# A change to a kernel

A Trainium2 kernel in raw Bass. Each change is traced through the code before it is run; then its result is given, and at the end why.

## The inputs

From the reference program:

~~~python
D_MODEL = 1024
BATCH = 1
SEQ = 256
DEPTH = 2
DEC_BATCH = 8
DEC_SEQ = 4
PAST_LEN = 256
PAGE_SIZE = 128
HEAD_DIM = 64
H_A = 8
H_B = 8
MIX_W_EVEN = (H_A + H_B) * HEAD_DIM
DIL_PATTERNS = ((128, 1), (512, 4), (2048, 16))
WINDOW_MAX = 2048
DIL_Q_BLOCK = 64
SB_Q_BLOCK = 128
SB_BIAS_INIT = -6.0
H_C = 4
DK_C = 128
DV_C = 128
H_D = 16
P_D = 64
N_D = 64
G_D = 4
D_INNER_D = H_D * P_D
CONV_W = 4
CONV_DIM = D_INNER_D + 2 * G_D * N_D
MIX_W_ODD = H_C * DV_C + D_INNER_D
IN_W_ODD = 2 * H_C * DK_C + 2 * H_C * DV_C + D_INNER_D + CONV_DIM + H_D
CHUNK = 64
D_FF = 2816
N_EXPERTS = 8
TOP_K = 2
D_FF_E = 3584
N_EVEN = (DEPTH + 1) // 2
N_ODD = DEPTH // 2
EPS = 1e-6
kernel_name = 'hybrid_dilated_stickbreak_hgrn2_mamba2_step'
~~~

The reference program's inputs, by name, type and shape:

~~~text
x_prompt: float32 [1, 256, 1024]
x_sample: float32 [8, 4, 1024]
cache_win_k: float32 [8, 1, 256, 8, 64]
cache_win_v: float32 [8, 1, 256, 8, 64]
cache_sb_k: float32 [20, 1, 128, 8, 64]
cache_sb_v: float32 [20, 1, 128, 8, 64]
page_table: int32 [8, 2]
state_hgrn: float32 [8, 1, 4, 128, 128]
state_ssm: float32 [8, 1, 16, 64, 64]
state_conv: float32 [8, 1, 3, 1536]
norm_mix_even: float32 [1, 1024]
w_in_even: float32 [1, 1024, 3072]
w_out_even: float32 [1, 1024, 1024]
sb_bias: float32 [1, 8]
norm_ffn_even: float32 [1, 1024]
w1_ffn: float32 [1, 1024, 2816]
w3_ffn: float32 [1, 1024, 2816]
w2_ffn: float32 [1, 2816, 1024]
norm_mix_odd: float32 [1, 1024]
w_in_odd: float32 [1, 1024, 4624]
hgrn_lb_logits: float32 [2, 512]
hgrn_gain: float32 [1, 512]
conv_w: float32 [1, 4, 1536]
conv_b: float32 [1, 1536]
dt_bias: float32 [1, 16]
a_log: float32 [1, 16]
d_skip: float32 [1, 16]
ssm_gain: float32 [1, 1024]
w_out_odd: float32 [1, 1536, 1024]
norm_ffn_odd: float32 [1, 1024]
w_router: float32 [1, 1024, 8]
we1: float32 [1, 8, 1024, 3584]
we3: float32 [1, 8, 1024, 3584]
we2: float32 [1, 8, 3584, 1024]
norm_final: float32 [1024]
~~~

## The kernel

This version passes the check below. Parts that the changes do not touch are left out, as marked.

~~~python
from contextlib import ExitStack
import concourse.bass as bass
import numpy as np
from concourse import mybir
F32 = mybir.dt.float32
F32R = mybir.dt.float32r
I32 = mybir.dt.int32
ALU = mybir.AluOpType
ACT = mybir.ActivationFunctionType
AX = mybir.AxisListType.X
P = 128
D = 1024
DC = D // P
TP = 256
NB, NT = 8, 4
TS = NB * NT
T = TP + TS
TILES = ((0, P), (P, P), (TP, TS))
# ... lines 19 to 27 left out
NE = 8
FE = 3584
FEC = FE // P
EPS = 1e-6
# ... lines 32 to 35 left out
CAP = 96
# ... lines 37 to 48 left out
VEC = {"norm_mix_even": 0, "norm_ffn_even": 8, "norm_mix_odd": 16, "norm_ffn_odd": 24, "norm_final": 32,
# ... lines 50 to 127 left out
    at, out = 0, {}
# ... lines 129 to 135 left out
    def up(self, by=1):
        self.total += by
        return self.sem, by
    def at(self, n):
        assert self.base + n > 0
        return self.sem, self.base + n
    def all(self):
        return self.sem, self.total
class Kernel:
# ... lines 145 to 150 left out
        self.ps = ctx.enter_context(nc.psum_tensor("ps", [P, 8, 512], F32))
# ... lines 152 to 158 left out
    def sb(self, ctx, name, shape, dt=F32):
        return ctx.enter_context(self.nc.sbuf_tensor(name, shape, dt))
# ... lines 161 to 171 left out
    def count(self, name):
        if name not in self.counts:
            self.counts[name] = Count(self.ctx.enter_context(self.nc.semaphore(name)))
        return self.counts[name]
# ... lines 176 to 179 left out
    def warm(self, pe, bank, times):
        for _ in range(times):
            pe.matmul(self.ps[:, bank, 0:T], self.const("ident"), self.ones_wide[:, :], start=True, stop=True)
    def const(self, name):
        a, b = self.core_at[name]
        return self.core[:, a:b]
# ... lines 186 to 200 left out
    def slot(self, n, how, width):
# ... lines 202 to 204 left out
        if how == "rows":
            return flat[:, 0:width * D].rearrange("p (k n) -> p k n", k=width)
        return flat.rearrange("p (k w n) -> p k w n", k=DC, w=2)
    def stream(self, sp, upto):
        for n in range(self.issued, min(upto, len(self.blocks))):
# ... lines 210 to 214 left out
            if how == "pair":
                for w, name in enumerate(("w1_ffn", "w3_ffn")):
# ... lines 217 to 220 left out
            self.landed[n] = loaded.sem, loaded.total
            self.issued = n + 1
    def arrived(self, n):
        return self.landed[n]
def stage_load(k, bias, bias8, pages):
    nc, ins = k.nc, k.ins
    START = k.core_at["ones"][1]
    assert k.core_at["ident"] == (0, P) and START == 2 * P
    with ExitStack() as s:
        tok = k.sb(s, "tok", [P, 3, D])
# ... lines 231 to 237 stand in the diff
                sp.dma_start(k.core[:, 0:START], ins["core_tables"][:, 0:START]).then_inc(*const_in.up(16))
                sp.dma_start(tok[:, 0:2, :], ins["x_prompt"][0].rearrange("(t p) d -> p t d", p=P)).then_inc(*x_in.up(16))
                sp.dma_start(tok[0:TS, 2, :], ins["x_sample"].rearrange("b t d -> (b t) d")).then_inc(*x_in.up(16))
                k.stream(sp, 1)
                sp.dma_start(k.core[:, START:], ins["core_tables"][:, START:]).then_inc(*k.count("tables_in").up(16))
                sp.dma_start(k.attn[:, :], ins["attn_tables"]).then_inc(*k.count("tables_in").up(16))
                sp.dma_start(pages[:, :], ins["page_table"].rearrange("b j -> (b j)").unsqueeze(0)).then_inc(*k.count("pages_in").up(16))
                sp.dma_start(bias8[:, :], ins["sb_bias"].rearrange("a h -> h a")).then_inc(*k.count("bias_in").up(16))
                sp.dma_start(bias[:, :], ins["sb_bias"].broadcast_to([P, 8])).then_inc(*k.count("bias_in").up(16))
            @block.scalar
# ... lines 248 to 256 stand in the diff
                for _ in range(WARM):
                    pe.matmul(k.ps[:, 6, 0:T], k.ones_wide[:, 0:P], k.ones_wide[:, :], start=True, stop=True)
                pe.wait_ge(*const_in.at(16))
# ... lines 260 to 267 stand in the diff
                        mm = pe.transpose(k.ps[:, 1 + c % 4, a:a + n], tok[0:n, i, P * c:P * c + P], ident[0:n, 0:n])
# ... lines 269 to 284 stand in the diff
    def square(self, act, c):
        act.activation(self.k.act[:, c, :], self.k.residual[:, c, :], ACT.Square).then_inc(*self.squared.up())
    def sum(self, pe, c):
        pe.wait_ge(*self.squared.at(c + 1))
        pe.matmul(self.k.ps[:, 0, 0:T], self.k.const("ones"), self.k.act[:, c, :], start=c == 0, stop=c == DC - 1)
    def sums(self, pe):
        for c in range(DC):
            self.sum(pe, c)
# ... lines 293 to 298 stand in the diff
    def roots(self, act, split=None):
# ... lines 300 to 309 stand in the diff
                    split.round_pieces(act, c)
                act.wait_ge(*self.normed.at(c + 1))
                act.copy(self.parts[0][:, c, :], self.k.act[:, c, :]).then_inc(*self.rounded.up())
    def apply(self, dve):
        k, parts = self.k, self.parts
# ... lines 315 to 322 stand in the diff
                                     ALU.mult, ALU.mult).then_inc(*self.normed.up())
            if parts and c >= 1:
                take_rest(c - 1)
        if parts:
            take_rest(DC - 1)
    def await_chunk(self, pe, c):
        pe.wait_ge(*(self.rest if self.parts else self.normed).at(c + 1))
def parts_of(k, s, tag, chunks):
    return [k.sb(s, f"x{n}{tag}", [P, chunks, T], F32R) for n in ("_hi", "_lo")]
class Joined:
# ... lines 333 to 349 left out
        at = slice(2 * n, 2 * n + 2)
# ... lines 351 to 356 left out
class GroupNorm:
    def __init__(self, k, x, rs):
        self.k, self.x, self.rs = k, x, rs
        self.rooted, self.scaled = k.count("root"), k.count("out")
    def roots(self, act):
        act.activation(self.rs, self.rs, ACT.Ln).then_inc(*self.rooted.up())
        act.wait_ge(*self.rooted.at(1))
        act.activation(self.rs, self.rs, ACT.Exp, scale=-0.5).then_inc(*self.rooted.up())
    def scale(self, dve, j):
# ... lines 366 to 368 left out
class Split:
# ... lines 370 to 377 left out
    def start(self):
        for h, (n, _, _, _) in enumerate(self.halves):
# ... lines 380 to 391 left out
    def start_products(self, pe, norm, x, tiles, done):
        self.k.warm(pe, 7, 6)
        pe.wait_ge(*norm.mean.at(1))
# ... lines 395 to 414 left out
        n, first, raw, _ = self.halves[h]
# ... lines 416 to 426 left out
    def products(self, pe, out, h, cols, rows, x, first, last, source=None):
# ... lines 428 to 437 left out
def gemm(k, tag, first, widths, x, copy_out, by_vector=False, upto=None, load_more=None, gain=None):
# ... lines 439 to 442 left out
    with ExitStack() as s:
# ... lines 444 to 447 left out
        squares = Squares(k)
# ... lines 449 to 503 left out
class RouterHead:
# ... lines 505 to 513 left out
        self.junk = work[:, 512:1024]
        self.gain, self.gains_in = k.const("head_pair"), k.count("x_in")
        at = k.core_at["ssd_past"][0]
# ... lines 517 to 522 left out
    def load(self, sp):
        k = self.k
        sp.dma_start(self.wr, k.ins["w_router"][0].rearrange("(c p) e -> p c e", p=P)).then_inc(*self.wr_in.up(16))
        sp.dma_start(self.gain, k.ins["norm_ffn_odd"][0].unsqueeze(0).broadcast_to([P, D])).then_inc(*self.gains_in.up(16))
        sp.dma_start(self.last_gain, k.ins["norm_final"].unsqueeze(0).broadcast_to([P, D])).then_inc(*self.gains_in.up(16))
# ... lines 528 to 534 left out
    def weigh(self, dve):
        gain = self.k.vec[:, VEC["norm_ffn_odd"]:VEC["norm_ffn_odd"] + DC].unsqueeze(2).broadcast_to([P, DC, NE])
# ... lines 537 to 539 left out
        dve.tensor_tensor(self.wr, self.wr, gain, ALU.mult).then_inc(*self.weighted.up())
# ... lines 541 to 577 left out
    def square(self, act, i, u):
        n = TILES[i][1]
        return act.activation(self.junk[0:n, :], self.turned_at(i, u), ACT.Square, accum_out=self.sums[0:n, u, i:i + 1])
    def take(self, act):
# ... lines 582 to 585 left out
        squared = self.k.count("squared")
        for u in range(2):
            act.wait_ge(*self.turned.at(u + 1))
            for i in range(3 - u):
                if u or i:
                    act.wait_ge(*squared.at(3 * u + i))
                self.square(act, i, u).then_inc(*squared.up())
# ... lines 593 to 611 left out
def gemm_rows(k, tag, first, total, x, source=None, norm=None, head=None):
# ... lines 613 to 616 left out
    last = len(halves) - 1
    with ExitStack() as s:
# ... lines 619 to 623 left out
        squares = Squares(k)
        with k.stage() as block:
# ... lines 626 to 665 left out
            def _(dve):
# ... lines 667 to 675 left out
                for m in range(DC):
                    dve.wait_ge(*half_done.at(last + m + 1))
# ... lines 678 to 700 left out
def stage_attention(k, qkv, v_tokens, k_tokens, keys, bias, bias8, pages):
# ... lines 702 to 705 left out
    with ExitStack() as s:
# ... lines 707 to 724 left out
        scored, taken, z_ready, exped, shifted, weighed, turned, copied, mixed, out = (k.count(n) for n in (
# ... lines 726 to 732 left out
        vals_in, pages_in, bias_in, biased, zeroed = (k.count(n) for n in ("vals_in", "pages_in", "bias_in", "row_bias", "zeroed"))
# ... lines 734 to 737 left out
        with k.stage() as block:
# ... lines 739 to 778 left out
            def _(pe):
                ident = k.const("ident")
# ... lines 781 to 817 left out
                def mix(i):
# ... lines 819 to 824 left out
                    for kt, j in [(kt, j) for pair in ((0, 2), (1, 3)) for kt in range(t + 1) for j in pair]:
                        h, r = 2 * (4 * m + 2 * g + j % 2) + j // 2, HD * (j // 2)
                        mm = pe.matmul(k.ps[r:r + HD, 4, P * (j % 2):P * (j % 2) + P],
                                       v_tokens[:, kt, HD * h:HD * h + HD], probT[:, kt, j, :], start=kt == 0, stop=kt == t,
                                       skip_group_check=True)
# ... lines 830 to 863 left out
                def mix_s(u):
# ... lines 865 to 868 left out
                    pe.matmul(k.ps[:, 7, :], probTs[0:TS, 2, :], v_tokens[0:TS, 2, at:at + 512], start=True, stop=False,
                              skip_group_check=True)
# ... lines 871 to 1060 left out
            def _(act):
# ... lines 1062 to 1088 left out
                def exps(i):
# ... lines 1090 to 1094 left out
                    if m == 0:
                        if i >= 2:
                            act.wait_ge(*turned.at(i - 1))
                        for j in range(4):
                            ins = act.activation(prob[:, i % 2, j, 0:W], z[:, i % 2, j, 0:W], ACT.Exp, bias=stat[:, i % 2, j:j + 1],
                                                 accum_out=stat[:, i % 2, 4 + j:5 + j])
# ... lines 1101 to 1175 left out
def stage_ffn_up(k, x, hidden_hi, hidden_lo):
    first = 8
    pair_done, gated, made, rounded, rest = (k.count(n) for n in ("pair_done", "gated", "hidden_made", "rounded", "rest"))
# ... lines 1179 to 1242 left out
IN_ODD_ORDER = [m for n in IN_ODD_BLOCKS for m in range(4 * n, min(4 * n + 4, DT + 1))]
IN_ODD_GROUPS = [(p,) if IN_ODD_ORDER[p] == DT else (p, p + 1)
                 for p in [*range(0, CC, 2), CC, *range(CC + 1, DT, 2)]]
def stage_in_odd(k, x, proj, conv_in, conv_in_s, dt, xc, hg, dta, par):
# ... lines 1247 to 1268 left out
    with ExitStack() as s:
# ... lines 1270 to 1274 left out
        with k.stage() as block:
# ... lines 1276 to 1317 left out
            def leave(eng, p):
                bank, m = k.ps[:, p % 7, :], IN_ODD_ORDER[p]
# ... lines 1320 to 1323 left out
                if m < DT:
                    copy(eng, conv_in_s[:, m - X, :, 3:3 + NT], bank[:, TP:T].rearrange("p (b t) -> p b t", t=NT)).then_inc(*placed.up())
# ... lines 1326 to 1328 left out
            def _(act):
# ... lines 1330 to 1332 left out
                def tap(c):
                    act.activation(outs(c), conv_in_s[:, c, :, 0:NT], ACT.Identity, scale=w(0, c), bias=bias(c)).then_inc(*first_tap.up())
                    act.activation(outp(c), conv_in[:, c, 0:TP], ACT.Identity, scale=w(0, c), bias=bias(c)).then_inc(*first_tap.up())
# ... lines 1336 to 1338 left out
                def extra(g):
                    if g == 3:
                        act.wait_ge(*lb_max.at(1))
                        act.activation(lb[:, 4:12], lb[:, 4:12], ACT.Exp).then_inc(*lb_exp.up())
                        act.wait_ge(*par_in.at(48))
                        act.activation(par[:, 3:4], par[:, 1:2], ACT.Exp).then_inc(*a_ready.up())
# ... lines 1345 to 1352 left out
                    if g == 8:
# ... lines 1354 to 1356 left out
                        act.activation(u[:, :], u[:, :], ACT.Ln, bias=1.0).then_inc(*log_ready.up())
                    if g == 9:
                        await_chunks(act, range(F_, F_ + 4))
                        act.activation(keep, f, ACT.Sigmoid, scale=-1.0).then_inc(*sigmoids.up())
                        act.wait_ge(*sigmoids.at(1))
                        act.activation(f, f, ACT.Sigmoid).then_inc(*sigmoids.up())
                    if g == 12:
                        act.wait_ge(*diffed.at(2))
                        act.activation(wend[:, :], wend[:, :], ACT.Exp).then_inc(*ended.up())
                    if g == 13:
                        act.wait_ge(*forget.at(1))
                        act.activation(f, f, ACT.Ln).then_inc(*logged.up())
# ... lines 1369 to 1383 left out
            def _(dve):
# ... lines 1385 to 1400 left out
                def extra(g):
# ... lines 1402 to 1434 left out
                    if g == 15:
# ... lines 1436 to 1440 left out
                        dve.tensor_copy(dta["last"][:, :, 0:3], conv_in[:, :, TP:TP + 3]).then_inc(*dve_step.up())
                        dve.tensor_copy(dta["last"][:, :, 3:27].rearrange("p c (b r) -> p c b r", r=3), conv_in_s[:, :, :, NT:NT + 3])\
# ... lines 1443 to 1460 left out
def stage_hgrn(k, proj, hg, mixed_out, dt, dta, par):
# ... lines 1462 to 1465 left out
    dtt, at_s, last = dta["tok"], dta["tok_s"], dta["last"]
# ... lines 1467 to 1470 left out
    with ExitStack() as s:
# ... lines 1472 to 1489 left out
        n_ = {x: k.count(x) for x in names}
# ... lines 1491 to 1502 left out
        SIDE = (7, 6)
        with k.stage() as block:
            @block.sync
            def _(sp):
# ... lines 1507 to 1520 left out
                for hf in range(2):
                    sp.wait_ge(*n_["state_new"].at(4 * hf + 4))
# ... lines 1523 to 1530 left out
            def _(dve):
# ... lines 1532 to 1542 left out
                def scale(l):
# ... lines 1544 to 1548 left out
                    dve.tensor_tensor(x1, x1, k1, ALU.mult).then_inc(*n_["level_x"].up())
                    dve.tensor_tensor(x2, x2, q2, ALU.mult).then_inc(*n_["level_x"].up())
# ... lines 1551 to 1557 left out
                def add_state(i):
# ... lines 1559 to 1562 left out
                    dve.tensor_tensor(at, at, k.ps[:, SIDE[c % 2], :].rearrange("p (b v) -> p b v", b=4), ALU.add).then_inc(*n_["state_new"].up())
# ... lines 1564 to 1573 left out
                for l in range(7):
# ... lines 1575 to 1577 left out
                    if l == 0:
                        dve.wait_ge(*n_["decays"].at(1))
                        dve.wait_ge(*n_["zeroed"].at(1))
# ... lines 1581 to 1593 left out
                for n, dst in enumerate((prompt_of(rs)[:, 0:512], prompt_of(rs)[:, 512:1024], sample_of(rs))):
                    dve.wait_ge(*n_["sum"].at(n + 1))
                    dve.tensor_scalar(dst, k.ps[:, 3 + n, 0:dst.shape[1]], 1.0 / P, EPS, ALU.mult, ALU.add).then_inc(*n_["mean"].up())
                add_state(6)
                add_state(7)
                dve.wait_ge(*n_["gated"].at(4))
                dve.wait_ge(*n_["root"].at(2))
# ... lines 1601 to 1607 left out
            def _(pool):
                pool.memset(q_own[:, :, :], 0.0).then_inc(*n_["zeroed"].up())
            @block.scalar
            def _(act):
                def level_exp(l):
                    x = X2[l % 2]
                    if levels[l] < 64:
                        act.wait_ge(*n_["diff"].at(2 * l + 2))
                        x = x[:, :, 0:span(levels[l])]
                        act.activation(x, x, ACT.Exp).then_inc(*n_["level_exp"].up())
# ... lines 1618 to 1628 left out
                def scale_state(i):
                    hf, c = i // 4, i % 4
                    for b in range(4 * hf, 4 * hf + 4):
                        last = NT * b + NT - 1
# ... lines 1633 to 1640 left out
                act.activation(eg[:, :, :], g[:, :, TP:T], ACT.Exp).then_inc(*n_["decays"].up())
# ... lines 1642 to 1645 left out
                act.activation(kd[:, :, TP:T], kd[:, :, TP:T], ACT.Exp).then_inc(*n_["exp"].up())
                level_exp(2)
                act.wait_ge(*n_["tokens_copied"].at(3))
                for b in range(NB):
                    ins = act.mul(vbd[:, b, :], vs[:, :], k.const("batch_of")[:, b:b + 1])
                ins.then_inc(*n_["by_sample"].up())
                level_exp(3)
                for c in range(4):
                    act.mul(gate[:, c, :], gate[:, c, :], k.vec[:, 48 + c:49 + c]).then_inc(*n_["gated"].up())
# ... lines 1655 to 1678 left out
                for n, dst in enumerate((prompt_of(sq)[:, 0:512], prompt_of(sq)[:, 512:1024], sample_of(sq))):
                    act.wait_ge(*n_["y_dot"].at(n + 1))
                    act.activation(dst, k.ps[:, n, 0:dst.shape[1]], ACT.Square).then_inc(*n_["sq"].up())
                act.wait_ge(*n_["mean"].at(3))
                act.activation(rs[:, :, :], rs[:, :, :], ACT.Ln).then_inc(*n_["root"].up())
                act.wait_ge(*n_["root"].at(1))
                act.activation(rs[:, :, :], rs[:, :, :], ACT.Exp, scale=-0.5).then_inc(*n_["root"].up())
# ... lines 1686 to 1695 left out
            def _(pe):
                ident = k.const("ident")
                tile = lambda x, c, i: x[:, c, P * i:P * i + P]
                def samples_dot(bank, at, x1, x2):
                    for c in range(4):
                        mm = pe.matmul(k.ps[TS * c:TS * c + TS, bank, at:at + P], x1[:, c, TP:T], x2[:, :, TP:T], start=True, stop=True,
                                       skip_group_check=True)
                    return mm
                def turn_samples(bank, x):
                    for c in range(4):
                        mm = pe.matmul(k.ps[TS * c:TS * c + TS, bank, 0:P], x[:, c, TP:T], ident, start=True, stop=True, skip_group_check=True)
# ... lines 1707 to 1718 stand in the diff
                            continue
                        for i in range(2):
                            mm = pe.matmul(k.ps[:, bank + i, P * c:P * c + P], tile(x, c, i), tile(x, c, i), start=True, stop=True)
                    if H <= 2:
                        mm = samples_dot(bank + 2, 0, x, x)
                    mm.then_inc(*n_["level_dot"].up())
                def state_samples(i):
                    hf, c = i // 4, i % 4
                    if i >= 2:
                        pe.wait_ge(*n_["state_new"].at(i - 1))
                    r = slice(TS * c, TS * c + TS)
                    pe.matmul(k.ps[:, SIDE[c % 2], :], kds[r, :], vbd[r, 4 * hf:4 * hf + 4, :], start=True, stop=True).then_inc(*n_["state_dot"].up())
                for i in range(2):
                    for c in range(4):
                        mm = pe.transpose(k.ps[:, i, P * c:P * c + P], tile(v, c, i), ident)
# ... lines 1734 to 1744 left out
                for b in range(NB):
                    for c in range(4):
                        mm = pe.matmul(k.ps[TS * c:TS * c + TS, 6, 0:P], q_own[:, c, TS * b:TS * b + TS], state[:, b, c, :],
                                       start=b == 0, stop=b == NB - 1, skip_group_check=True)
                mm.then_inc(*n_["inter_dot"].up())
                pe.wait_ge(*n_["kd_done"].at(1))
                for c in range(4):
                    mm = pe.transpose(k.ps[:, 7, P * c:P * c + P], tile(kd, c, 0), ident)
# ... lines 1753 to 1755 left out
                for c in range(4):
                    mm = pe.transpose(k.ps[:, 6, P * c:P * c + P], tile(kd, c, 1), ident)
# ... lines 1758 to 1789 left out
                pe.matmul(k.ps[:, 2, 0:P], from_state[:, :], ident, start=False, stop=True).then_inc(*n_["y_dot"].up())
                sq = X2[0]
                for n, src in enumerate((prompt_of(sq)[:, 0:512], prompt_of(sq)[:, 512:1024], sample_of(sq))):
                    pe.wait_ge(*n_["sq"].at(n + 1))
                    pe.matmul(k.ps[:, 3 + n, 0:src.shape[1]], k.const("ones"), src, start=True, stop=True).then_inc(*n_["sum"].up())
                state_samples(6)
                state_samples(7)
                pe.wait_ge(*n_["mean"].at(3))
                for n in range(3):
                    for c in range(4):
                        mm = pe.transpose(k.ps[0:27, 3 + n, P * c:P * c + P], last[:, 4 * n + c, :], ident)
                    mm.then_inc(*last_turned.up())
                pairs = k.const("head_pair")
                pe.wait_ge(*n_["state_new"].at(7))
                for m, src in enumerate((dta["acum"], dt, dta["wend"])):
                    for i in range(2):
                        pe.transpose(k.ps[:, 7, 48 * i + 16 * m:48 * i + 16 * m + 16], src[:, P * i:P * i + P], ident[0:HM, 0:HM])
                    for w in range(4):
                        pe.matmul(k.ps[TS * w:TS * w + TS, 7, 96 + 16 * m:112 + 16 * m], src[:, TP:T], ident[0:HM, 0:HM], start=True, stop=True,
                                  skip_group_check=True)
# ... lines 1810 to 1817 stand in the diff
    sp.dma_start(dta["rows"][:, n % 2, :, :], rows).then_inc(*landed.up(16))
    dta["rows_in"].append(landed.all())
def stage_ssd(k, proj, xc, dta, mixed_out, source):
    dtt, at_s, rows, rows_s, ebc = (dta[x] for x in ("tok", "tok_s", "rows", "rows_s", "ebc"))
    first_out = 4
    dve_step = k.count("dve_step")
    with ExitStack() as s:
        xt = k.sb(s, "x_tokens", [P, 2, D])
        xs = k.sb(s, "x_samples", [P, 2, 2, P])
        bt = k.sb(s, "b_tokens", [P, 2, 256])
        bs = k.sb(s, "b_samples", [P, 2, 64])
# ... lines 1829 to 1845 left out
        names = ("state_in", "tokens_turned", "cb_dot", "cb_copied", "diff", "exp", "scores", "y_dot", "y_taken",
                 "st_turned", "st_copied", "ebc_exp", "inter_dot", "inter_tok", "inter_taken", "zeroed", "placed", "xw", "by_sample",
                 "state_dot", "state_new", "statep", "stored", "scaled", "sq", "sum", "mean", "root", "out")
        n_ = {x: k.count(x) for x in names}
# ... lines 1850 to 1862 left out
        with k.stage() as block:
            @block.sync
            def _(sp):
# ... lines 1866 to 1872 left out
                for n, (src, dst) in enumerate(zip(parts(state), dram_parts(k.outs[13]))):
                    sp.wait_ge(*n_["state_new"].at(5 + n))
                    sp.dma_start(dst, src).then_inc(*n_["stored"].up(16))
            @block.tensor
            def _(pe):
                ident = k.const("ident")
                def y_prompt(j):
                    m, bank = sc[j % 2], 5 + j % 2
# ... lines 1881 to 1887 left out
                    for u in range(2):
                        mm = pe.matmul(k.ps[half(u), bank, P:TP], xt[:, 1, half(2 * j + u)], m[:, u, TP:TP + P], start=False, stop=True,
                                       skip_group_check=True)
# ... lines 1891 to 1903 left out
                def state_samples(i):
# ... lines 1905 to 1909 left out
                    if i >= 6:
                        pe.wait_ge(*n_["state_new"].at(i - 5))
# ... lines 1912 to 1923 left out
                for j in range(8):
                    mm = pe.matmul(k.ps[quarter(j % 4), 0, P * (j // 4):P * (j // 4) + P], xc[:, j, TP:T], ident, start=True, stop=True,
                                   skip_group_check=True)
                mm.then_inc(*n_["tokens_turned"].up())
                pe.wait_ge(*x_taken.at(2))
                for j in range(8):
                    mm = pe.matmul(k.ps[quarter(j % 4), 1, P * (j // 4):P * (j // 4) + P], xc[:, 8 + j // 4, TP:T], ident, start=True, stop=True,
                                   skip_group_check=True)
# ... lines 1932 to 1939 left out
                for q in range(4):
                    for J in range(2):
                        r = half(q // 2)
                        mm = pe.matmul(k.ps[quarter(q), 3 + q // 2, TS * J:TS * J + TS], xc[r, 8 + J, TP:T], xc[r, 10 + J, TP:T], start=True, stop=True,
                                       skip_group_check=True)
# ... lines 1945 to 1990 left out
                pe.wait_ge(*n_["state_new"].at(6))
                for g in range(4):
# ... lines 1993 to 1995 left out
                    mm.then_inc(*n_["sum"].up())
            @block.vector
            def _(dve):
# ... lines 1999 to 2015 left out
                def decay_state(j):
                    at = state[:, :, slot(j), :]
                    last = ebc[:, j, NT - 1:TS:NT].unsqueeze(2).broadcast_to([P, NB, 64])
                    dve.tensor_tensor(at, at, last, ALU.mult).then_inc(*dve_step.up())
                def new_state(i):
                    at = state[:, :, slot(i), :]
                    dve.wait_ge(*n_["state_dot"].at(i + 2))
                    dve.tensor_tensor(at, at, k.ps[:, STATE_BANKS[i], :].rearrange("p (b n) -> p b n", b=NB), ALU.add).then_inc(*n_["state_new"].up())
# ... lines 2024 to 2038 left out
                for n in range(2):
                    r = half(n)
                    dve.tensor_tensor(gms[r, :, :], k.ps[r, 3 + n, 0:2 * TS].rearrange("p (J t) -> p J t", J=2),
                                      k.const("ssd_past_s")[r, :].unsqueeze(1).broadcast_to([64, 2, TS]), ALU.mult).then_inc(*n_["cb_copied"].up())
                score(1)
                dve.wait_ge(*n_["zeroed"].at(1))
# ... lines 2045 to 2096 left out
                for g in range(4):
                    dve.wait_ge(*n_["sum"].at(g + 1))
                    dve.tensor_scalar(rs[:, g, :], k.ps[:, 1 + g, 0:T], 1.0 / 256, EPS, ALU.mult, ALU.add).then_inc(*n_["mean"].up())
            @block.gpsimd
            def _(pool):
                pool.memset(c_own[:, :, :], 0.0).then_inc(*n_["zeroed"].up())
            @block.scalar
            def _(act):
                def decay(j):
# ... lines 2106 to 2117 left out
                    act.activation(d[:, :, :], d[:, :, :], ACT.Exp, scale=-1.0).then_inc(*n_["exp"].up())
# ... lines 2119 to 2121 left out
                def square(j):
                    act.wait_ge(*n_["scaled"].at(j + 1 + (j >= 4)))
                    act.activation(dta["sq"][:, j, 0:TP], mixed_out[:, first_out + j, 0:TP], ACT.Square).then_inc(*n_["sq"].up())
# ... lines 2125 to 2138 left out
                act.activation(ebc[:, :, :], ebc[:, :, :], ACT.Exp).then_inc(*n_["ebc_exp"].up())
                act.wait_ge(*diff_s.at(1))
                act.activation(decs[:, :, :, :], decs[:, :, :, :], ACT.Exp, scale=-1.0).then_inc(*exp_s.up())
# ... lines 2142 to 2161 left out
                act.activation(dta["sq"][:, 0:8, TP:T], mixed_out[:, first_out:first_out + 8, TP:T], ACT.Square).then_inc(*n_["sq"].up())
# ... lines 2163 to 2176 left out
    at = r % DOWN_SLOTS
# ... lines 2178 to 2184 left out
def stage_experts(k, moe, head):
    UP, DOWN = 32, 14
# ... lines 2187 to 2191 left out
    with ExitStack() as s:
# ... lines 2193 to 2198 left out
        tok = k.sb(s, "xn_tokens", [P, 3, D])
# ... lines 2200 to 2203 left out
        rstd = k.sb(s, "rstd_tokens", [P, 3])
# ... lines 2205 to 2225 left out
        head.junk = spare[:, 800:800 + 512]
# ... lines 2227 to 2235 left out
        vals_in, rows_in, added, squared, ready, rooted, done, stored = (k.count(x) for x in (
            "vals_in", "rows_in", "residual_added", "squared", "mean", "root", "normed", "stored"))
        summed, copied, averaged, inverted, exp_in, exped, ranked, counted, slotted, found = (k.count(x) for x in (
            "summed", "copied", "scaled", "weighed", "diff", "exped", "ranked", "past_placed", "slotted", "found"))
        half_x, tabled, xn_made, dve_step = (k.count(x) for x in ("placed", "taps", "tokens_copied", "dve_step"))
        cleared, zeros_in, diagonal, spread, own_made, combined = (k.count(x) for x in (
            "zeroed", "kv_stored", "turned_s", "mixed_s", "masked_s", "mixed"))
        def n_before_last(eng):
            return eng.value_load(table[0:1, ITEMS + 1:ITEMS + 2], min_val=NE - 1, max_val=MAX_ITEMS - 1)
        def homes_of(i):
            n = TILES[i][1]
# ... lines 2247 to 2249 left out
        with k.stage() as block:
            xn_in = stored.at(48)
            @block.sync
            def _(sp):
                def free_up(i, b):
                    sp.wait_ge(up_used, i * UP + (b - UP_SLOTS + 2))
                def free_down(i, r):
                    sp.wait_ge(down_used, i * DOWN + (r + 1))
# ... lines 2258 to 2261 left out
                def downs(i, e, blocks):
                    for r in blocks:
                        free_down(i, r)
                        load_down(k, sp, moe, e, r)
# ... lines 2266 to 2271 left out
                late = range(DOWN_SLOTS, DOWN)
# ... lines 2273 to 2283 left out
                downs(0, e, late)
                starts_of_next(0, e_next, range(1, UP_SLOTS))
                last = n_before_last(sp)
                with sp.Fori(1, last) as i:
                    e, e_next = expert(i), expert(i + 1)
                    ups(i, e, range(UP_SLOTS, UP))
                    downs(i, e, range(DOWN_SLOTS))
                    starts_of_next(i, e_next, range(1))
                    downs(i, e, late)
                    starts_of_next(i, e_next, range(1, UP_SLOTS))
                def take_rows(u, dst, landed):
                    for i, (a, n) in enumerate(TILES):
# ... lines 2296 to 2304 stand in the diff
                    sp.wait_ge(*done.at(i + 1))
                    dst = k.outs[0][0, a:a + n, :] if i < 2 else k.outs[1].rearrange("b t d -> (b t) d")
                    sp.dma_start(dst, rows[i]).then_inc(*stored.up(16))
                sp.wait_ge(*stored.at(96))
            @block.gpsimd
            def _(pool):
                pool.sem_inc(up_used, 1)
                pool.sem_inc(down_used, DOWN_SLOTS)
                pool.sem_inc(silu_done, 1)
                pool.sem_inc(mult_done, 1)
                pool.sem_inc(hid_turned, 1)
                pool.wait_ge(*tabled.at(1))
                last = n_before_last(pool)
                with pool.Fori(0, last) as i:
# ... lines 2319 to 2333 left out
            def _(pe):
                def item(i, opening=False):
                    pe.wait_ge(xg_ready, i + 1)
                    for n in range(2):
                        for w in range(2):
                            pe.wait_ge(mult_done if w else silu_done, i * 2 + (n + 1))
                            for c in range(DC):
# ... lines 2341 to 2343 left out
                                for g in range(3):
                                    for q in range(4):
                                        mm = pe.matmul(k.ps[32 * q:32 * q + 32, 3 * w + g, 0:FW], xg[:, c, g, :], block_of[:, q, :],
                                                       start=c == 0, stop=c == DC - 1, skip_group_check=True)
# ... lines 2348 to 2353 left out
                    for r in range(DOWN):
# ... lines 2355 to 2372 left out
                def spread_homes():
                    pe.wait_ge(*diagonal.at(2))
# ... lines 2375 to 2377 left out
                def combine():
                    pe.wait_ge(*own_made.at(6))
                    pe.wait_ge(y_copied, last + 1)
                    pe.wait_ge(item_taken, last + 2)
# ... lines 2382 to 2399 left out
                for g in range(3):
                    for i, (_, n) in enumerate(TILES):
                        if g == 0 and i != 1:
                            pe.wait_ge(*copied.at(3 + i // 2))
# ... lines 2404 to 2413 left out
                last = n_before_last(pe)
# ... lines 2415 to 2419 left out
            def _(dve):
# ... lines 2421 to 2428 left out
                ones = k.ones_wide[:, 0:CAP]
# ... lines 2430 to 2437 left out
                for i in range(3):
                    dve.tensor_scalar(at_first[:, i, :], slots[:, :], spot0[:, i:i + 1], rstd[:, i:i + 1], ALU.is_equal, ALU.mult)                       .then_inc(*slotted.up())
# ... lines 2440 to 2482 left out
                for i, (_, n) in enumerate(TILES):
                    for q in range(4):
                        quarter = lambda a: a.rearrange("p (c q r) -> p q c r", c=DC, q=4)[:, q, :, :]
                        dve.scalar_tensor_tensor(tok[0:n, i, 256 * q:256 * q + 256].rearrange("p (c r) -> p c r", c=DC), quarter(rows[i][0:n, :]),
                                                 rstd[0:n, i:i + 1], quarter(head.gain[0:n, :]), ALU.mult, ALU.mult).then_inc(*xn_made.up())
# ... lines 2488 to 2501 left out
                ident = k.const("ident").unsqueeze(1).broadcast_to([P, 3, P])
                dve.tensor_tensor(at_slot[:, 0, :, :], ident, home[:, 1, :].unsqueeze(2).broadcast_to([P, 3, P]), ALU.mult).then_inc(*diagonal.up())
                dve.tensor_tensor(at_slot[:, 1, :, :], ident, moe["gate"][:, 1, :].unsqueeze(2).broadcast_to([P, 3, P]), ALU.mult).then_inc(*diagonal.up())
# ... lines 2505 to 2524 left out
                last = n_before_last(dve)
# ... lines 2526 to 2547 left out
                def mean(j):
                    n = TILES[j][1]
                    dve.wait_ge(*squared.at(j + 1))
                    dve.tensor_scalar(stat[0:n, j, 0:1], stat[0:n, j, 0:1], 1.0 / D, EPS, ALU.mult, ALU.add).then_inc(*ready.up())
                def scale(j):
# ... lines 2553 to 2566 left out
            def _(act):
                head.square(act, 2, 1).then_inc(*summed.up())
                act.copy(tail[:, 0:512], head.turned_at(2, 0)).then_inc(*copied.up())
                act.wait_ge(*averaged.at(1))
                act.activation(rstd[:, :], rstd[:, :], ACT.Ln).then_inc(*inverted.up())
                act.wait_ge(*inverted.at(1))
                act.activation(rstd[:, :], rstd[:, :], ACT.Exp, scale=-0.5).then_inc(*inverted.up())
                for i in range(3):
                    act.copy(rows[i][:, 512:D], head.turned_at(i, 1)).then_inc(*copied.up())
                act.wait_ge(*exp_in.at(1))
                act.activation(gate[:, :, :], gate[:, :, :], ACT.Exp).then_inc(*exped.up())
                for i, (a, n) in enumerate(TILES):
                    act.wait_ge(*xn_made.at(4 * i + 4))
                    act.dma_start(moe["xn_dram"].ap()[a:a + n, :], tok[0:n, i, :]).then_inc(*stored.up(16))
# ... lines 2581 to 2589 left out
                def copy_y(i):
                    act.wait_ge(down_used, i * DOWN + (DOWN + DOWN_SLOTS))
                    act.copy(y[:, 0:2, :], k.ps[:, 6, :].rearrange("p (g d) -> p g d", g=2)).then_inc(y_copied, 1)
                    act.copy(y[:, 2, :], k.ps[:, 7, 0:256]).then_inc(item_taken, 1)
                last = n_before_last(act)
# ... lines 2595 to 2601 left out
                def square(j):
                    n = TILES[j][1]
                    act.wait_ge(*added.at(6 + j + 1))
                    act.activation(first[j], rows[j], ACT.Square, accum_out=stat[0:n, j, 0:1]).then_inc(*squared.up())
                def root(j):
                    n = TILES[j][1]
                    act.wait_ge(*ready.at(j + 1))
                    act.activation(stat[0:n, j, 1:2], stat[0:n, j, 0:1], ACT.Ln).then_inc(*rooted.up())
                    act.wait_ge(*rooted.at(2 * j + 1))
                    act.activation(stat[0:n, j, 1:2], stat[0:n, j, 1:2], ACT.Exp, scale=-0.5).then_inc(*rooted.up())
# ... lines 2612 to 2706 left out
~~~

## The check

Each version is built for the chip and then run in the instruction-level simulator with its race detector on. The run must end, and the outputs must be finite and agree with the reference within bounds. A version can fail by a data race, a semaphore race, a deadlock, NaN or inf, wrong values, a read of memory that it has not written, or a refusal by the build. The simulator fills memory that was never written with NaN and refuses most reads of bytes that still belong to an earlier tile.

## Change 1, to the kernel above

~~~diff
--- before.py
+++ after.py
@@ -231,7 +231,10 @@
         rows = k.sb(s, "rows", [P, P])
         const_in, vec_in, x_in = k.count("const_in"), k.count("vec_in"), k.count("x_in")
         turned, copied = k.count("turned"), k.count("copied")
-        squares = Squares(k)
+        squared, mean, root, diagonal = (k.count(n) for n in ("squared", "mean", "root", "gated"))
+        rstd = k.sb(s, "rstd_tokens_even", [P, 3])
+        diag = k.sb(s, "rstd_diagonal", [P, 3, P])
+        junk = k.act[:, :, :].rearrange("p c t -> p (c t)")
         with k.stage() as block:
             @block.sync
             def _(sp):
@@ -248,9 +251,17 @@
             def _(act):
                 act.dma_start(rows[0:NVEC, :], ins["vectors"]).then_inc(*vec_in.up(16))
                 act.preload_act_table_set(LOG_EXP)
-                for c in range(DC):
-                    act.wait_ge(*copied.at(c + 1))
-                    squares.square(act, c)
+                act.wait_ge(*k.count("zeroed").at(2))
+                act.wait_ge(*x_in.at(32))
+                for i, (_, n) in enumerate(TILES):
+                    if i == 2:
+                        act.wait_ge(*squared.at(1))
+                    act.activation(junk[0:n, D * (i % 2):D * (i % 2) + D], tok[0:n, i, :], ACT.Square, accum_out=rstd[0:n, i:i + 1])\
+                       .then_inc(*squared.up())
+                act.wait_ge(*mean.at(1))
+                act.activation(rstd[:, :], rstd[:, :], ACT.Ln).then_inc(*root.up())
+                act.wait_ge(*root.at(1))
+                act.activation(rstd[:, :], rstd[:, :], ACT.Exp, scale=-0.5).then_inc(*root.up())
             @block.tensor
             def _(pe):
                 pe.wait_ge(*k.count("zeroed").at(1))
@@ -260,8 +271,6 @@
                 ident = k.const("ident")
                 pe.wait_ge(*x_in.at(32))
                 for c in range(DC):
-                    if c >= 2:
-                        squares.sum(pe, c - 2)
                     if c >= 4:
                         pe.wait_ge(*copied.at(c - 3))
                     for i, (a, n) in enumerate(TILES):
@@ -269,16 +278,25 @@
                     mm.then_inc(*turned.up())
                 pe.wait_ge(*vec_in.at(16))
                 pe.transpose(k.ps[:, 5, 0:NVEC], rows[0:NVEC, :], ident[0:NVEC, 0:NVEC]).then_inc(*turned.up())
-                squares.sum(pe, DC - 2)
-                squares.sum(pe, DC - 1)
+                k.warm(pe, 6, 3)
+                pe.wait_ge(*diagonal.at(1))
+                for i, (a, n) in enumerate(TILES):
+                    pe.matmul(k.ps[:, 0, a:a + n], k.const("ones")[0:n, :], diag[0:n, i, 0:n], start=i == 0, stop=True, skip_group_check=True)
             @block.vector
             def _(dve):
                 dve.memset(k.ones_wide[:, :], 1.0).then_inc(*k.count("zeroed").up())
+                dve.memset(rstd[:, :], 0.0).then_inc(*k.count("zeroed").up())
                 for c in range(DC):
                     dve.wait_ge(*turned.at(c + 1))
                     dve.tensor_copy(k.residual[:, c, :], k.ps[:, 1 + c % 4, 0:T]).then_inc(*copied.up())
                 dve.wait_ge(*turned.at(DC + 1))
                 dve.tensor_copy(k.vec[:, :], k.ps[:, 5, 0:NVEC]).then_inc(*copied.up())
+                dve.wait_ge(*squared.at(3))
+                dve.tensor_scalar(rstd[:, :], rstd[:, :], 1.0 / D, EPS, ALU.mult, ALU.add).then_inc(*mean.up())
+                dve.wait_ge(*root.at(2))
+                dve.wait_ge(*const_in.at(16))
+                dve.tensor_tensor(diag[:, :, :], k.const("ident").unsqueeze(1).broadcast_to([P, 3, P]),
+                                  rstd[:, :].unsqueeze(2).broadcast_to([P, 3, P]), ALU.mult).then_inc(*diagonal.up())
 class Squares:
     def __init__(self, k):
         self.k, self.squared = k, k.count("squared")
@@ -293,6 +311,7 @@
 class Norm:
     def __init__(self, k, s, gain, parts=None):
         self.k, self.gain, self.parts = k, gain, parts
+        self.has_root = gain == "norm_mix_even"
         self.rstd = k.sb(s, f"rstd_{gain}", [P, T])
         self.mean, self.root = k.count("mean"), k.count("root")
         self.normed, self.rounded, self.rest = k.count("normed"), k.count("x_rounded"), k.count("x_rest")
@@ -300,10 +319,11 @@
         rstd = self.rstd[:, :]
         if split:
             split.round_pieces(act, 0)
-        act.wait_ge(*self.mean.at(1))
-        act.activation(rstd, rstd, ACT.Ln).then_inc(*self.root.up())
-        act.wait_ge(*self.root.at(1))
-        act.activation(rstd, rstd, ACT.Exp, scale=-0.5).then_inc(*self.root.up())
+        if not self.has_root:
+            act.wait_ge(*self.mean.at(1))
+            act.activation(rstd, rstd, ACT.Ln).then_inc(*self.root.up())
+            act.wait_ge(*self.root.at(1))
+            act.activation(rstd, rstd, ACT.Exp, scale=-0.5).then_inc(*self.root.up())
         if self.parts:
             for c in range(DC):
                 if c:
@@ -315,8 +335,12 @@
         def take_rest(c):
             dve.wait_ge(*self.rounded.at(c + 1))
             dve.tensor_tensor(parts[1][:, c, :], k.act[:, c, :], parts[0][:, c, :].bitcast(F32), ALU.subtract).then_inc(*self.rest.up())
-        dve.tensor_scalar(self.rstd[:, :], k.ps[:, 0, 0:T], 1.0 / D, EPS, ALU.mult, ALU.add).then_inc(*self.mean.up())
-        dve.wait_ge(*self.root.at(2))
+        if self.has_root:
+            dve.tensor_copy(self.rstd[:, :], k.ps[:, 0, 0:T]).then_inc(*self.root.up())
+            dve.wait_ge(*self.root.at(1))
+        else:
+            dve.tensor_scalar(self.rstd[:, :], k.ps[:, 0, 0:T], 1.0 / D, EPS, ALU.mult, ALU.add).then_inc(*self.mean.up())
+            dve.wait_ge(*self.root.at(2))
         for c in range(DC):
             g = VEC[self.gain] + c
             dve.scalar_tensor_tensor(k.act[:, c, :], k.residual[:, c, :], k.vec[:, g:g + 1], self.rstd[:, :],
@@ -1707,12 +1731,10 @@
                     return mm
                 def dot(bank, l):
                     H, x = levels[l], X2[l % 2]
+                    pe.wait_ge(*n_["level_x"].at(2 * l + 2))
                     if l == 0:
                         pe.wait_ge(*n_["tokens_copied"].at(3))
                     pe.wait_ge(*n_["level_in"].at(max(l, 1)))
-                    if l == 6:
-                        k.warm(pe, bank, 5)
-                    pe.wait_ge(*n_["level_x"].at(2 * l + 2))
                     for c in range(4):
                         if H == P:
                             mm = pe.matmul(k.ps[:, bank, P * c:P * c + P], tile(x, c, 0), tile(x, c, 1), start=True, stop=True)
@@ -1810,8 +1832,6 @@
                 for j in range(8):
                     mm = pe.matmul(k.ps[:, 7, 144 + j:145 + j], pairs[0:HM, P * j:P * j + P], par[:, 2:3], start=True, stop=True)
                 mm.then_inc(*dt_turned.up())
-                pe.wait_ge(*n_["state_new"].at(8))
-                k.warm(pe, SIDE[1], 4)
 def load_rows(k, sp, dta, n):
     landed = k.count(f"keys_in{n % 2}")
     rows = dta["rows_dram"].ap()[4 * n:4 * n + 4, :].unsqueeze(0).broadcast_to([P, 4, TP])
@@ -2296,9 +2316,10 @@
                         sp.dma_start(dst[i], moe["y_dram"].ap()[T * u + a:T * u + a + n, :]).then_inc(*landed.up(16))
                 e = slice(NE - 1, NE)
                 ups(last, e, range(UP_SLOTS, UP))
-                downs(last, e, range(DOWN))
+                downs(last, e, range(DOWN - 2))
                 sp.wait_ge(y_stored, last * 48)
                 take_rows(0, first, vals_in)
+                downs(last, e, range(DOWN - 2, DOWN))
                 sp.wait_ge(up_used, last * UP + (UP + 1))
                 take_rows(1, second, rows_in)
                 for i, (a, n) in enumerate(TILES):
~~~

### Trace

1. The diff, in order.
- `stage_load` setup: `Squares` goes; counts `squared`, `mean`, `root` and `gated` (as `diagonal`) arrive, with `rstd` [128,3], `diag` [128,3,128] and `junk`, a flat view of `k.act`.
- Scalar queue: three token squares with `accum_out`, then Ln and Exp.
- Tensor queue: the column sums go; three warms on bank 6 and three `diag` matmuls into bank 0 arrive.
- Vector queue: a memset, the mean and the diagonal.
- `Norm`: `has_root`; `roots` and `apply` branch on it.
- `stage_hgrn`: one wait moves, and warms are removed with a `state_new.at(8)` wait.
- `stage_experts`: `take_rows(0, ...)` moves ahead of the last two down loads.

2. Junk slots. `k.act` holds 8*288 = 2304 floats per partition. i=0 writes 0:1024, i=1 writes 1024:2048, and i=2 writes 0:1024 on 32 partitions. Does i=2 collide with i=0? `act.wait_ge(*squared.at(1))` comes first. The highest element is 2047, within 2304. No printed line of this stage reads `k.act`.

3. Are the token rows present? `x_in` is raised 16 by each of two DMAs, so `x_in.at(32)` means both landed. Tile 2 reads only `tok[0:32, 2, :]`, exactly what was loaded.

4. The `rstd` cells. Column 2 has accumulator output on partitions 0..31 only. Partitions 32..127 come from `dve.memset(rstd[:, :], 0.0)`, the second `zeroed` increment; ACT waits for `zeroed.at(2)`. Both increments come from DVE in order, so PE's `zeroed.at(1)` still names the `ones_wide` memset. DVE waits `squared.at(3)`, then forms x/1024 + 1e-6. The unused rows become 1e-6, whose Ln and Exp(-0.5) give 1000, finite.

5. Same-engine hazards on `rstd`. The Trainium skill's Vector engine page warns that program order does not make a read after write safe. Ln waits `mean.at(1)`, Exp waits `root.at(1)`, and DVE waits `root.at(2)`. Each link has a semaphore. `diag` reads `ident` after `const_in.at(16)`, the first table DMA, which covers ident and ones.

6. Bank 0. PE waits `diagonal.at(1)`. i=0 writes columns 0:128, i=1 128:256, i=2 256:288, with contractions 128, 128 and 32. Only i=0 has start. Do i=1 and i=2 add onto stale data? The Trainium skill's PSUM page says `first_mm` clears the bits of the whole 2 KiB bank in the written quadrants, and that a matmul without it overwrites where the bit is clear. The columns are disjoint and all 128 output partitions are covered, so both overwrite. Every column t becomes rstd[t] on every partition. The old code divided column sums from the same table by D, so `ones` holds 1.0.

7. Warms on bank 6 follow PE's own earlier writes there, and no reader of bank 6 is printed in this stage. DVE reads banks 1 to 5. The transposes keep `copied.at(c - 3)`, so bank reuse is unchanged. The `vec` transpose precedes the warms and still increments `turned`.

8. `Norm` for `norm_mix_even`. DVE copies bank 0 into the [128,288] tile, raises `root` to 1, waits for it, then applies the gains. ACT no longer touches this tile and runs its rounding on `normed`. Values match: Exp(-0.5 Ln(mean + EPS)) either way. Other gains keep the old branch, with `root` at 2.

9. Does anyone still wait on `mean` for this norm? `Split.start_products` contains `pe.wait_ge(*norm.mean.at(1))`. In the `has_root` branch nothing printed increments `mean` during that stage, so a caller passing the even norm would hang. Its call sites are left out, as is the body of `gemm`. The other PE gate, `await_chunk`, uses `normed` or `rest`, and both are still raised. `bank = k.ps[:, p % 7, :]` in `stage_in_odd` leaves bank 7 free for the warm of `start_products`, which fits the odd norm as its user, where `mean` is raised. This remains a real risk that the printed lines do not establish.

10. `dot` in `stage_hgrn`. For l=0 the waits become `level_x.at(2)`, `tokens_copied.at(3)`, `level_in.at(1)`; for l=3 `level_x.at(8)`, `level_in.at(3)`; for l=6 `level_x.at(14)`, `level_in.at(6)`. Nothing is issued between them except the removed warm, so PE passes them under the same conjunction. The matmuls that follow start with start=True and did not need the warm's data.

11. The tail's `state_new.at(8)` guarded only the removed warm on bank 6. The SP queue still waits for `state_new` 8 before storing the second half. No later PE instruction follows in that stage.

12. Experts tail. SP now waits `free_down` for r=0..11, then `y_stored` at last*48, loads `first`, and then issues r=12 and 13. Can `y_stored` need those loads? last*48 counts items 0..last-1 at 48 each, whose downs were issued earlier, so no cycle shows. Could `first` overlay live storage? Formerly `down_used` had reached last*14+14, now last*14+12. The allocation of `first` is left out; `take_rows(1, second)` keeps its `up_used` wait after the down loads, unchanged in order. The DRAM rows read are guarded by the same value as before.

13. Space grows by 12 + 1536 bytes per partition inside the load stage's scope, which is small. `diag` operands are fp32 in SBUF at partition 0; both broadcasts are read only.

14. Weighing. The riskiest new access is the two no-start matmuls into bank 0, closed by `start=i == 0` and the bank-wide clear. The remaining doubt is the PE wait on `mean` from step 9, which would be a certain deadlock if the even projection used it, followed by the earlier `first` load from step 12. Neither is established by printed lines, so the forecast leans to a pass with deadlock as the main alternative.

Verdict before the run: it passes the check (chance of passing: 66 in 100).

### Result

The version deadlocked.

~~~text
DeadlockException: Deadlock detected!
simulate(): machine quiescent with 18 timeline(s) still parked — deadlock:
  core 0 I-1014: parked on SemWait { wait: SyncWait { sync_type: semaphore, id: 96, ant_name: Some("barrier_Pool_Activation_PE_DVE_SP_gather"), wait_mode: sem_ge_imm, wait_value: Some(4), wait_reg: None }, receive_overhead_ns: 8 }
  core 0 I-172: parked on SemWait { wait: SyncWait { sync_type: semaphore, id: 118, ant_name: Some("lo_done"), wait_mode: sem_ge_imm, wait_value: Some(4), wait_reg: None }, receive_overhead_ns: 0 }
  core 0 I-194: parked on SemWait { wait: SyncWait { sync_type: semaphore, id: 106, ant_name: Some("mean"), wait_mode: sem_ge_imm, wait_value: Some(2), wait_reg: None }, receive_overhead_ns: 12 }
  core 0 I-877: parked on SemWait { wait: SyncWait { sync_type: semaphore, id: 114, ant_name: Some("product_done"), wait_mode: sem_ge_imm, wait_value: Some(1), wait_reg: None }, receive_overhead_ns: 8 }
  core 0 I-958: parked on SemWait { wait: SyncWait { sync_type: semaphore, id: 114, ant_name: Some("product_done"), wait_mode: sem_ge_imm, wait_value: Some(2), wait_reg: None }, receive_overhead_ns: 7 }
[cut]
~~~

## Trying a fix

Step 9 named this fault. I-194 waits for `mean` at 2: `stage_load` left 1, and `norm.mean.at(1)` asks for one more. The `has_root` branch raises only `root`. Raising `mean` on the copy out of bank 0 meets every such wait.

~~~diff
--- before.py
+++ after.py
@@ -337,6 +337,6 @@
             dve.tensor_tensor(parts[1][:, c, :], k.act[:, c, :], parts[0][:, c, :].bitcast(F32), ALU.subtract).then_inc(*self.rest.up())
         if self.has_root:
-            dve.tensor_copy(self.rstd[:, :], k.ps[:, 0, 0:T]).then_inc(*self.root.up())
-            dve.wait_ge(*self.root.at(1))
+            dve.tensor_copy(self.rstd[:, :], k.ps[:, 0, 0:T]).then_inc(*self.mean.up())
+            dve.wait_ge(*self.mean.at(1))
         else:
             dve.tensor_scalar(self.rstd[:, :], k.ps[:, 0, 0:T], 1.0 / D, EPS, ALU.mult, ALU.add).then_inc(*self.mean.up())
~~~

`mean` reaches 2 when DVE has finished reading bank 0, the same meaning the old `tensor_scalar` gave it, so PE passes and may overwrite that bank. DVE still waits for its own copy before the gains. No printed line needs `root` in that stage, since `roots` skips its waits there. The main risk is a later fault that the hang hid, such as the earlier `take_rows(0, first, vals_in)`, whose storage is left out. Chance of passing: 83 in 100.

The patched version passed the check.

The pass confirms that the missing signal was `mean`: the patch cures the fault and keeps the whole change, with no order beyond what the branch had. That `start_products` holds the parked wait and that the count's base was 1 rest on left-out lines; the pass fits both. The moved loads and the removed warms were not tested alone, and the patched version was not run on a chip.

## Why change 1 failed

A `wait_ge` needs an increment that reaches its value; the rule comes from the code and the message. Before the change `apply` raised `mean` for every norm, on the instruction that read bank 0, and that protected the wait. The Trainium skill's page on debugging hangs names unsatisfiable semaphore waits as a cause of hangs, so a chip would hang too (not run).

The trace in hindsight. Step 9 found the right line, `pe.wait_ge(*norm.mean.at(1))`, and said that the `has_root` branch leaves it unmet. It kept the risk open but discounted it, because `bank = k.ps[:, p % 7, :]` in `stage_in_odd` leaves bank 7 free for the warm. A free bank in one stage does not show that no other stage calls `start_products`. In print, `start_products` takes any `norm` with no test of `has_root`, and `roots` runs `split.round_pieces(act, 0)` before the new branch, so a split norm of either kind is provided for.

Step 8 checked only DVE and ACT in the even norm, so its agreement in value was not agreement in signals. The second doubt, the earlier `take_rows(0, first, vals_in)` of step 12, is also in the patched version, which passed the simulator; that leaves the chip open.

To carry over. When a branch of a shared helper drops an increment or moves it to another semaphore, list every wait on the old one, on other engines too, and treat a waiter that accepts any instance as reached by the new branch until a printed line excludes it.
